# A change to a kernel

A Trainium2 kernel in Tile. Each change is traced through the code before it is run; then its result is given, and at the end why.

## The inputs

From the reference program:

~~~python
D_MODEL = 2048
BATCH = 1
SEQ = 256
DEPTH = 1
A_HEADS = 8
A_HEAD_DIM = 128
A_WIDTH = A_HEADS * A_HEAD_DIM
CHUNK = 128
B_HEADS = 8
B_HEAD_DIM = 128
B_WIDTH = B_HEADS * B_HEAD_DIM
Q_BLOCK = 128
IN_WIDTH = 2 * A_WIDTH + 3 * B_WIDTH + 2 * D_MODEL
N_EXPERTS = 16
N_GROUPS = 4
EXPERTS_PER_GROUP = N_EXPERTS // N_GROUPS
TOP_K = 2
GROUP_SCORE_K = 2
D_EXPERT = 1024
EXPERT_BLOCK = 128
PLE_DIM = 256
ALPHA = (2 * DEPTH) ** 0.25
DEEPNORM_BETA = (8 * DEPTH) ** -0.25
LN_EPS = 1e-5
kernel_name = "hybrid_gmlp_stickbreak_moe_deepnorm"
_drawn_inputs = setup_inputs
def setup_inputs(seed: int = 0) -> dict:
    key = jax.random.key(seed)
    ks = jax.random.split(key, 24)
    def nrm(k, shape, scale):
        return jax.random.normal(k, shape, jnp.float32) * scale
    return {
        "x": nrm(ks[0], (BATCH, SEQ, D_MODEL), 1.0),
        "p": nrm(ks[1], (DEPTH, BATCH, SEQ, PLE_DIM), 1.0),
        "w_in": nrm(ks[2], (DEPTH, D_MODEL, IN_WIDTH), D_MODEL ** -0.5),
        "gmlp_ln_g": 1.0 + nrm(ks[3], (DEPTH, A_WIDTH), 0.02),
        "gmlp_ln_b": nrm(ks[4], (DEPTH, A_WIDTH), 0.02),
        "gmlp_ws": nrm(ks[5], (DEPTH, A_HEADS, CHUNK, CHUNK), CHUNK ** -0.5),
        "gmlp_bs": 1.0 + nrm(ks[6], (DEPTH, A_HEADS, CHUNK), 0.02),
        "w_out_a": nrm(ks[7], (DEPTH, A_WIDTH, D_MODEL), A_WIDTH ** -0.5),
        "w_out_b": nrm(ks[8], (DEPTH, B_WIDTH, D_MODEL), B_WIDTH ** -0.5),
        "w_o": nrm(ks[9], (DEPTH, D_MODEL, D_MODEL), D_MODEL ** -0.5 * DEEPNORM_BETA),
        "ln1_g": 1.0 + nrm(ks[10], (DEPTH, D_MODEL), 0.02),
        "ln1_b": nrm(ks[11], (DEPTH, D_MODEL), 0.02),
        "router_w": nrm(ks[12], (D_MODEL, N_EXPERTS), D_MODEL ** -0.5),
        "router_bias": nrm(ks[13], (N_EXPERTS,), 0.01),
        "exp_w_gate": nrm(ks[14], (DEPTH, N_EXPERTS, D_MODEL, D_EXPERT), D_MODEL ** -0.5),
        "exp_w_up": nrm(ks[15], (DEPTH, N_EXPERTS, D_MODEL, D_EXPERT), D_MODEL ** -0.5),
        "exp_w_down": nrm(ks[16], (DEPTH, N_EXPERTS, D_EXPERT, D_MODEL), D_EXPERT ** -0.5 * DEEPNORM_BETA),
        "ple_w_gate": nrm(ks[17], (DEPTH, D_MODEL, D_MODEL), D_MODEL ** -0.5),
        "ple_w_proj": nrm(ks[18], (DEPTH, PLE_DIM, D_MODEL), PLE_DIM ** -0.5 * DEEPNORM_BETA),
        "ln2_g": 1.0 + nrm(ks[19], (DEPTH, D_MODEL), 0.02),
        "ln2_b": nrm(ks[20], (DEPTH, D_MODEL), 0.02),
    }
def setup_inputs(seed=0):
    import zlib
    import numpy as np
    out = dict(_drawn_inputs(seed))
    spreads = {}
    factors = {'gmlp_ln_g': 15.434, 'gmlp_ln_b': 12.765, 'gmlp_bs': 5.784, 'ln2_g': 8.471, 'ln2_b': 8.358}
    for name, (base, spread) in spreads.items():
        noise = np.random.default_rng([zlib.crc32(name.encode()), seed]).standard_normal(out[name].shape)
        drawn = base * np.exp(spread * noise) if base else spread * noise
        out[name] = jnp.asarray(drawn.astype(out[name].dtype))
    for name, factor in factors.items():
        out[name] = (out[name] * factor).astype(out[name].dtype)
    return out
~~~

## The kernel

This version passes the check below. Parts that the changes do not touch are left out, as marked.

~~~python
from collections import deque
from contextlib import ExitStack
import concourse.bass as bass
import concourse.tile as tile
from concourse import mybir
from concourse._compat import with_exitstack
F32 = mybir.dt.float32
F32R = mybir.dt.float32r
I32 = mybir.dt.int32
BF = mybir.dt.bfloat16
AF = mybir.ActivationFunctionType
OP = mybir.AluOpType
AX = mybir.AxisListType
PSUM = bass.MemoryType.PSUM
T = 256
D = 2048
DC = 16
NH = 8
NE = 16
NG = 4
CAP = 64
ALPHA = 2.0 ** 0.25
EPS = 1e-5
SCALE = 128.0 ** -0.5
NB = 12
PLE0 = 6
@with_exitstack
def trunk(ctx, tc, I, out):
    nc = tc.nc
    PE, ACT, DVE, POOL, SP = nc.tensor, nc.scalar, nc.vector, nc.gpsimd, nc.sync
    consts = ctx.enter_context(tc.tile_pool(name="consts", bufs=1))
    big = ctx.enter_context(tc.tile_pool(name="big", bufs=NB))
    tp = ctx.enter_context(tc.tile_pool(name="tp", bufs=5))
    psum = ctx.enter_context(tc.tile_pool(name="psum", bufs=4, space=PSUM))
    ctx.enter_context(tc.manual_schedule())
    live = [0]
    def B(name, dt=F32):
        assert live[0] < NB, name
        live[0] += 1
        return big.tile([128, 4096], dt, name=name, tag="big")
    def free(n=1):
        live[0] -= n
    def S(name, dt=F32):
        return tp.tile([128, 512], dt, name=name, tag="t")
    def MM():
        return psum.tile([128, 512], F32, name="mm", tag="mm")
    def AUX():
        return psum.tile([128, 512], F32, name="aux", tag="aux")
    def C(name, shape, dt=F32):
        return consts.tile(shape, dt, name=name)
    loads = []
    tiles = {}
    state = {"next": 0, "reserve": 0, "ahead": 12}
    def spec(key, parts):
        loads.append((key, parts))
    w_in, w_oa, w_ob, w_o = I["w_in"], I["w_out_a"], I["w_out_b"], I["w_o"]
    def spec_in(kind, i, base):
        spec((kind, i), [(slice(0, 4096), w_in[base + i].rearrange("p c f -> p (c f)"))])
    for i in range(4):
        spec_in("vb", i, 16)
# ... lines 61 to 67 left out
    for i in range(8):
        spec_in("ga", i, 20)
        spec_in("gb", i, 28)
        spec(("ab", i), [(slice(0, 2048), w_oa[i].rearrange("p c f -> p (c f)")),
                         (slice(2048, 4096), w_ob[i].rearrange("p c f -> p (c f)"))])
    for i in range(8):
        spec(("wo", i), [(slice(0, 4096), w_o[i].rearrange("p c f -> p (c f)"))])
    wg, wu, wd = I["exp_w_gate"], I["exp_w_up"], I["exp_w_down"]
    def spec_ple(i):
        spec(("ple", i), [(slice(0, 4096), I["ple_w_gate"][i].rearrange("p c f -> p (c f)"))])
    def gu_src(w, e, i):
        return w[e].rearrange("(c p) f -> p c f", p=128)[:, 4 * i:4 * i + 4, :]
    def d_src(e, i):
        return wd[e].rearrange("(c p) f -> p c f", p=128)[:, 2 * i:2 * i + 2, :]
    def d_cols(e, o, n):
        return wd[e].rearrange("(c p) f -> p c f", p=128)[:, :, o:o + n]
    def spec_exp(e):
        for i in range(4):
            spec(("eg", e, i), [(None, gu_src(wg, e, i), 4)])
            spec(("eu", e, i), [(None, gu_src(wu, e, i), 4)])
        for i in range(4):
            if e < NE - 1:
                spec(("ed", e, i), [(None, d_src(e, i), 2)])
            else:
                n = 256 if i < 3 else 128
                spec(("ed", e, i), [(None, d_cols(e, h * 1024 + i * 256 + o, n), 8, (2 * o // n + h) * 8 * n, n)
                                    for o in range(0, 256, n) for h in range(2)])
    for e in range(NE):
        spec_exp(e)
        if e == PLE0 - 1:
            spec(("wp", 0), [(None, I["ple_w_proj"].rearrange("(c p) d -> p c d", p=128), 2)])
        if 0 <= e - PLE0 < 8:
            spec_ple(e - PLE0)
    def keep(n=1):
        state["reserve"] += n
    def BR(name):
        keep(-1)
        return B(name)
    def load_one():
        key, parts = loads[state["next"]]
        t = B("w")
        for p in parts:
            if p[0] is None:
                d = t if len(p) == 3 else t[:, p[3]:p[3] + 8 * p[4]]
                SP.dma_start(d.rearrange("p (c f) -> p c f", c=p[2]), p[1])
            else:
                SP.dma_start(t[:, p[0]], p[1])
        tiles[key] = t
        state["next"] += 1
        state["out"] = state.get("out", 0) + 1
    def prefetch():
        while (state["next"] < len(loads) and live[0] + state["reserve"] < NB
               and state.get("out", 0) < state["ahead"]):
            load_one()
    def take(key):
        while key not in tiles:
            load_one()
        return tiles.pop(key)
    def done():
        free()
        state["out"] -= 1
        prefetch()
    bg = deque()
    def pop_bg(n=1):
        for _ in range(n):
            if bg:
                f = bg.popleft()
                if f:
                    f()
    def drain():
        while bg:
            bg.popleft()()
    ACT_TABLE = "natural_log_exp_and_others"
# ... lines 141 to 157 left out
    POOL.iota(jp, pattern=[[1, 128]], base=0, channel_multiplier=-1, allow_small_or_imprecise_dtypes=True)
    ident = C("ident", [128, 128])
    DVE.tensor_scalar(ident, jp, 0.0, None, op0=OP.is_equal)
    tail = C("tail", [128, 128])
    DVE.tensor_scalar(tail, jp, 0.0, None, op0=OP.is_le)
    capm = C("capm", [128, 128])
    DVE.tensor_scalar(capm, jp, 0.0, None, op0=OP.is_gt)
    before = C("before", [128, 128], BF)
    DVE.tensor_copy(before, capm)
    DVE.tensor_scalar(capm, capm, 4.0e30, -1.0e30, op0=OP.mult, op1=OP.add)
    ones = C("ones", [128, 128])
# ... lines 169 to 171 left out
    slots = C("slots", [128, 2, 64])
    POOL.iota(slots, pattern=[[0, 2], [1, 64]], base=1, channel_multiplier=0, allow_small_or_imprecise_dtypes=True)
# ... lines 174 to 184 left out
    def xsplit(c):
        s = slice(c * 256, (c + 2) * 256)
        h = xh[:, c:c + 2, :].rearrange("p c t -> p (c t)")
        ACT.activation(h, xr[:, s], AF.Copy)
        DVE.tensor_sub(xl[:, c:c + 2, :].rearrange("p c t -> p (c t)"), xr[:, s], h.bitcast(F32))
# ... lines 190 to 196 left out
    def plan(keys):
        for k in keys:
            for p in range(8):
                psplit["list"].append((k, p))
# ... lines 201 to 219 left out
    LA = 3
    def next_piece():
        while len(pieces) <= LA and psplit["i"] < len(psplit["list"]):
            split_next()
        return pieces.popleft()
# ... lines 225 to 250 left out
    def block(f, ops_h, ops_l):
        ps = MM()
        for p in range(8):
            f(ps, p, ops_h, ops_l, p == 0, p == 7, 2 * p)
        return ps
# ... lines 256 to 263 left out
    hs = {}
# ... lines 265 to 279 left out
        hs[h] = (zs, l)
    def att2(h):
        zs, l = hs[h]
        su = AUX()
        PE.matmul(su[:, 0:256], tail, l[:, 0:256], start=True, stop=False, skip_group_check=True)
        PE.matmul(su[:, 128:256], ones, l[:, 256:384], start=False, stop=True, skip_group_check=True)
        PE.matmul(su[:, 256:384], tail, l[:, 256:384], start=True, stop=True, skip_group_check=True)
        DVE.tensor_sub(zs[:, 0:384], zs[:, 0:384], su[:, 0:384])
        ACT.activation(zs[:, 0:384], zs[:, 0:384], AF.Exp)
    def att3(h):
        a, _ = hs.pop(h)
        o = AUX()
        PE.matmul(o[:, 0:256], vbv[:, 0, 0, h * 128:(h + 1) * 128], a[:, 0:256], start=True, stop=False,
                  skip_group_check=True)
        PE.matmul(o[:, 128:256], vbv[:, 0, 1, h * 128:(h + 1) * 128], a[:, 256:384], start=False, stop=True,
                  skip_group_check=True)
        ACT.activation(obx[:, 0, h, :], o[:, 0:256], AF.Copy)
        DVE.tensor_sub(obx[:, 1, h, :], o[:, 0:256], obx[:, 0, h, :].bitcast(F32))
    def att_bg(h0):
        h1 = h0 + 1
        bg.extend([lambda: att1(h0), lambda: att1(h1), lambda: att2(h0), lambda: att2(h1),
                   lambda: att3(h0), lambda: att3(h1)])
    for i in range(4):
        ps = block(xs_piece, xh, xl)
        DVE.tensor_copy(vbv[:, 0, :, i * 256:(i + 1) * 256], ps.rearrange("p (a f) -> p a f", a=2))
    for i in range(4):
        ps = block(ws_piece, xh, xl)
        ACT.activation(qk[:, 0, 2 * i:2 * i + 2, :].rearrange("p h t -> p (h t)"), ps, AF.Copy, scale=SCALE)
        ps = block(ws_piece, xh, xl)
# ... lines 309 to 312 left out
        ps = block(xs_piece, xh, xl)
# ... lines 314 to 326 left out
    POOL.affine_select(wsT, wsT, pattern=[[0, NH], [1, 128]], compare_op=OP.is_ge, fill=0.0, base=0,
                       channel_multiplier=-1)
# ... lines 329 to 334 left out
    def v_gelu(a, k):
        vv = v[:, a, k * 512:(k + 1) * 512]
        ACT.activation(vv, vv, AF.Gelu_apprx_tanh)
    def v_stats():
        for a in range(2):
            for k in range(2):
                DVE.bn_stats(vst[:, a, k, :], v[:, a, k * 512:(k + 1) * 512])
        for a in range(2):
            DVE.bn_aggr(vmv[:, a, :], vst[:, a, :, :])
        DVE.tensor_scalar(vrs, vmv[:, :, 1], EPS, None, op0=OP.add)
        POOL.tensor_tensor(vrs, vrs, half, op=OP.pow)
    def v_norm(a, k):
        ks = slice(k * 512, (k + 1) * 512)
        vv = v[:, a, ks]
        DVE.tensor_scalar(vv, vv, vmv[:, a, 0:1], vrs[:, a:a + 1], op0=OP.subtract, op1=OP.mult)
        DVE.tensor_mul(vv, vv, lng[:, ks])
        DVE.tensor_add(vv, vv, lnb[:, ks])
    two = [(a, k) for a in range(2) for k in range(2)]
    bg.extend([lambda a=a, k=k: v_gelu(a, k) for a, k in two])
    bg.append(v_stats)
    bg.extend([lambda a=a, k=k: v_norm(a, k) for a, k in two])
    for i in range(4):
        ps = block(ws_piece, xh, xl)
        ACT.activation(uT[:, 2 * i:2 * i + 2, :].rearrange("p h t -> p (h t)"), ps, AF.Gelu_apprx_tanh)
    def gate(h):
        f = AUX()
        for a in range(2):
            PE.matmul(f[:, a * 128:(a + 1) * 128], v[:, a, h * 128:(h + 1) * 128], wsT[:, h, :],
                      start=True, stop=True)
        y = S("y")
        DVE.tensor_tensor(y[:, 0:256].rearrange("p (a t) -> p a t", a=2),
                          f[:, 0:256].rearrange("p (a t) -> p a t", a=2),
                          bsB[:, h:h + 1, :].to_broadcast([128, 2, 128]), op=OP.add)
        DVE.tensor_mul(y[:, 0:256], y[:, 0:256], uT[:, h, :])
        ACT.activation(yax[:, 0, h, :], y[:, 0:256], AF.Copy)
        DVE.tensor_sub(yax[:, 1, h, :], y[:, 0:256], yax[:, 0, h, :].bitcast(F32))
    drain()
    for h in range(NH):
        bg.append(lambda h=h: gate(h))
    mixh = mixl = None
    for i in range(8):
# ... lines 376 to 381 left out
        if i == 0:
            drain()
            free(2)
            mixh = B("mixh", F32R).rearrange("p (c t) -> p c t", c=DC)
            mixl = B("mixl", F32R).rearrange("p (c t) -> p c t", c=DC)
        for k, src in ((0, yax), (1, obx)):
            ps = MM()
            for p in range(4):
                ws_piece(ps, p, src[:, 0], src[:, 1], p == 0, p == 3, 2 * p)
            DVE.tensor_mul(sg[k], sg[k], ps)
        POOL.tensor_add(sg[0], sg[0], sg[1])
        mh = mixh[:, 2 * i:2 * i + 2, :].rearrange("p c t -> p (c t)")
        ml = mixl[:, 2 * i:2 * i + 2, :].rearrange("p c t -> p (c t)")
        ACT.activation(mh, sg[0], AF.Copy)
        DVE.tensor_sub(ml, sg[0], mh.bitcast(F32))
    free(4)
    x1 = B("x1").rearrange("p (a d) -> p a d", a=2)
    SP.dma_start(x1, I["x"].rearrange("(a p) d -> p a d", p=128))
    gc = C("gc", [128, 2, DC])
    SP.dma_start(gc[:, 0, :], I["ln1_gT"])
    SP.dma_start(gc[:, 1, :], I["ln1_bT"])
    rw = S("rw").rearrange("p (c e) -> p c e", c=DC)
    DVE.memset(rw, 0.0)
    SP.dma_start(rw[:, :, 0:NE], I["router_w"])
    rb = C("rb", [128, NE])
    SP.dma_start(rb, I["router_bias"].to_broadcast([128, NE]))
    lst = C("lst", [128, 2, 8, 6])
    lmv = C("lmv", [128, 2, 2])
    lrs = C("lrs", [128, 2])
    lnm = C("lnm", [128, 2])
    for i in range(8):
        ps = block(xs_piece, mixh, mixl)
        xb = x1[:, :, i * 256:(i + 1) * 256]
        DVE.scalar_tensor_tensor(xb, xb, ALPHA, ps.rearrange("p (a f) -> p a f", a=2), op0=OP.mult, op1=OP.add)
        for a in range(2):
            DVE.bn_stats(lst[:, a, i, :], x1[:, a, i * 256:(i + 1) * 256])
    free(3)
    xg0 = B("xg")
    prefetch()
    for a in range(2):
        DVE.bn_aggr(lmv[:, a, :], lst[:, a, :, :])
    DVE.tensor_scalar(lrs, lmv[:, :, 1], EPS, None, op0=OP.add)
    POOL.tensor_tensor(lrs, lrs, half, op=OP.pow)
    def busy(n):
        ps = AUX()
        for _ in range(n):
            PE.matmul(ps, ones_b, ones_b[:, None, :].to_broadcast([128, 4, 128]), start=True, stop=True)
    busy(13)
    def transposed(pr, dst):
        ps = AUX()
        for j in range(2):
            c = 2 * pr + j
            for a in range(2):
                PE.transpose(ps[:, j * T + a * 128:j * T + (a + 1) * 128], x1[:, a, c * 128:(c + 1) * 128], ident)
        c = 2 * pr
        ACT.activation(dst[:, 0, :], ps[:, 0:T], AF.Identity, scale=gc[:, 0, c:c + 1], bias=gc[:, 1, c:c + 1])
        c = 2 * pr + 1
        DVE.tensor_scalar(dst[:, 1, :], ps[:, T:2 * T], gc[:, 0, c:c + 1], gc[:, 1, c:c + 1],
                          op0=OP.mult, op1=OP.add)
    rps = AUX()
    def route_mm(pr, xt):
        for j in range(2):
            c = 2 * pr + j
            g = c % 4
            PE.matmul(rps[32 * g:32 * g + 32, 0:T], rw[:, c, :], xt[:, j, :], start=(c < 4), stop=(c >= 12),
                      skip_group_check=True, tile_position=(0, 32 * g))
    DVE.scalar_tensor_tensor(lnm, lmv[:, :, 0], -1.0, lrs, op0=OP.mult, op1=OP.mult)
    for q in range(4):
        qs = slice(q * 512, (q + 1) * 512)
        DVE.tensor_scalar(x1[:, 0, qs], x1[:, 0, qs], lmv[:, 0, 0:1], lrs[:, 0:1], op0=OP.subtract, op1=OP.mult)
        ACT.activation(x1[:, 1, qs], x1[:, 1, qs], AF.Identity, scale=lrs[:, 1:2], bias=lnm[:, 1:2])
    xts = {}
    for pr in range(8):
        xts[pr] = S("xt").rearrange("p (c t) -> p c t", c=2)
        transposed(pr, xts[pr])
        if pr % 2 == 1 and pr > 1:
            route_mm(pr - 3, xts[pr - 3])
            route_mm(pr - 2, xts[pr - 2])
    route_mm(6, xts[6])
    route_mm(7, xts[7])
    def r3(name, *shape):
        return C(name, [128, *shape])
    lt = S("lt")
    DVE.tensor_copy(lt[:, 0:256], rps[:, 0:256])
    busy(2)
    lg = AUX()
    for a in range(2):
        PE.transpose(lg[:, a * 128:(a + 1) * 128], lt[:, a * 128:(a + 1) * 128], ident)
    busy(16)
    logit = r3("logit", 2, NE)
    DVE.tensor_reduce(logit, lg[:, 0:256].rearrange("p (a g e) -> p a e g", a=2, g=4)[:, :, 0:NE, :], axis=AX.X,
                      op=OP.add)
    aff = r3("aff", 2, NE)
    ACT.activation(aff, logit, AF.Sigmoid)
    sel = r3("sel", 2, NE)
    DVE.tensor_tensor(sel, aff, rb[:, None, :].to_broadcast([128, 2, NE]), op=OP.add)
    sg4 = sel.rearrange("p a (g e) -> p (a g) e", g=NG)
    cmpt = S("cmpt")[:, 0:256].rearrange("p (k a i j) -> p k a i j", k=2, a=8, i=4)
    gt, eq = cmpt[:, 0], cmpt[:, 1]
    sj = sg4[:, :, None, :].to_broadcast([128, 8, 4, 4])
    se = sg4[:, :, :, None].to_broadcast([128, 8, 4, 4])
    pair = r3("pair", 8, 6)
    gs = r3("gs", 2, NG)
    gm = r3("gm", 2)
    gk = r3("gk", 2, NG)
    A = r3("A", 2, NE)
# ... lines 488 to 492 left out
    DVE.tensor_tensor(gt, sj, se, op=OP.is_gt)
    DVE.tensor_reduce(gs.rearrange("p a g -> p (a g)"), pair, axis=AX.X, op=OP.max)
    DVE.tensor_tensor(eq, sj, se, op=OP.is_equal)
    DVE.tensor_reduce(gm, gs, axis=AX.X, op=OP.max)
    DVE.tensor_tensor(eq, eq, low[:, None, :, :].to_broadcast([128, 8, 4, 4]), op=OP.mult)
    DVE.tensor_tensor(gk, gs, gm[:, :, None].to_broadcast([128, 2, NG]), op=OP.is_equal)
    DVE.tensor_tensor(gt, gt, eq, op=OP.add)
    DVE.tensor_tensor(gk, gk, gidx[:, None, :].to_broadcast([128, 2, NG]), op=OP.mult)
    DVE.tensor_reduce(A4, gt, axis=AX.X, op=OP.add)
    DVE.tensor_reduce(gm, gk, axis=AX.X, op=OP.max)
# ... lines 503 to 509 left out
    pos = r3("pos", 2, NE)
# ... lines 511 to 513 left out
    PE.matmul(cnt[:, 0:NE], ones_b, Ab[:, 0, :], start=True, stop=False)
    PE.matmul(cnt[:, 0:NE], ones_b, Ab[:, 1, :], start=False, stop=True)
    wA = r3("wA", 2, NE)
    ws = r3("ws", 2)
    cmax = C("cmax", [128, 1])
    cmi = C("cmi", [128, 1], I32)
    def weights():
        DVE.tensor_mul(wA, aff, A)
        DVE.tensor_reduce(ws, wA, axis=AX.X, op=OP.add)
        DVE.reciprocal(ws, ws)
        DVE.tensor_tensor(wA, wA, ws[:, :, None].to_broadcast([128, 2, NE]), op=OP.mult)
        DVE.tensor_reduce(cmax, cnt[:, 0:NE], axis=AX.X, op=OP.max)
        DVE.tensor_copy(cmi, cmax)
    grp = {}
    back = {}
    long = {}
    def onehot(g, xg):
        P = S("P").rearrange("p (a e s) -> p a e s", a=2, e=4)
        es = slice(4 * g, 4 * g + 4)
        for a in range(2):
            DVE.tensor_tensor(P[:, a], slots[:, 0:1, :].to_broadcast([128, 4, CAP]),
                              pos[:, a, es, None].to_broadcast([128, 4, CAP]), op=OP.is_equal)
        grp[g] = (P.rearrange("p a e s -> p a (e s)"), xg.rearrange("p (c s) -> p c s", c=DC))
    def weighted(e):
        if not long.get("misc"):
            long["misc"] = BR("misc").rearrange("p (i f) -> p i f", i=8)
            long["pT"] = long["misc"][:, 7, :].rearrange("p (c t) -> p c t", c=2)
            SP.dma_start(long["pT"], I["pT"])
        W = long["misc"][:, 2, :].rearrange("p (a e k s) -> p a e k s", a=2, e=2, k=2)
        PT = long["misc"][:, (e // 2) % 2, :]
        ps = AUX()
        for k in range(2):
            for a in range(2):
                DVE.tensor_scalar(W[:, a, k], slots, pos[:, a, e + k:e + k + 1], wA[:, a, e + k:e + k + 1],
                                  op0=OP.is_equal, op1=OP.mult)
                PE.transpose(ps[:, k * T + a * 128:k * T + (a + 1) * 128],
                             W[:, a, k].rearrange("p k s -> p (k s)"), ident)
        ACT.activation(PT, ps, AF.Copy)
        back[e] = PT[:, 0:T]
        back[e + 1] = PT[:, T:2 * T]
    def gather(g, cp):
        P, xg = grp[g]
        ps = AUX()
        for j in range(2):
            c = 2 * cp + j
            for a in range(2):
                PE.matmul(ps[:, j * 256:(j + 1) * 256], x1[:, a, c * 128:(c + 1) * 128], P[:, a, :],
                          start=(a == 0), stop=(a == 1))
        for j in range(2):
            c = 2 * cp + j
            if j == 0:
                ACT.activation(xg[:, c, :], ps[:, 0:256], AF.Identity, scale=gc[:, 0, c:c + 1], bias=gc[:, 1, c:c + 1])
            else:
                DVE.tensor_scalar(xg[:, c, :], ps[:, 256:512], gc[:, 0, c:c + 1], gc[:, 1, c:c + 1],
                                  op0=OP.mult, op1=OP.add)
    def keep_T(pr):
        if pr == 0:
            long["x1T"] = BR("x1T").rearrange("p (c t) -> p c t", c=DC)
        transposed(pr, long["x1T"][:, 2 * pr:2 * pr + 2, :])
    def residual(q, a):
        ps = AUX()
        for j in range(4):
            PE.transpose(ps[:, j * 128:(j + 1) * 128], long["x1T"][:, 4 * q + j, a * 128:(a + 1) * 128], ident)
        xb = long["acc"][:, a, q * 512:(q + 1) * 512]
        DVE.scalar_tensor_tensor(xb, ps, ALPHA, xb, op0=OP.mult, op1=OP.add)
    def ple(i):
# ... lines 580 to 585 left out
        for a in range(2):
            for c in range(2):
                PE.matmul(pw[:, a * 256:(a + 1) * 256], long["pT"][:, c, a * 128:(a + 1) * 128], long["wp"][:, c, cs],
                          start=(c == 0), stop=(c == 1))
        ps = MM()
        for c in range(DC):
            for a in range(2):
                PE.matmul(ps[:, a * 256:(a + 1) * 256], x1T[:, c, a * 128:(a + 1) * 128], w[:, c, :],
                          start=(c == 0 and a == 0), stop=(c == DC - 1), skip_group_check=True)
            if c % 8 == 7:
                pop_bg()
        s = S("s")
        ACT.activation(s, ps, AF.Sigmoid)
        DVE.tensor_mul(s, s, pw)
        POOL.tensor_add(long["acc"][:, :, cs], long["acc"][:, :, cs], s.rearrange("p (a f) -> p a f", a=2))
        done()
        if i == 7:
            free(2)
    def mm_gu(ps, x, w, c):
        for hf in range(2):
            PE.matmul(ps[64 * hf:64 * hf + 64, :], x, w[:, hf * 512:(hf + 1) * 512],
                      start=(c == 0), stop=(c == DC - 1), skip_group_check=True, tile_position=(0, 64 * hf))
    def hidden(pg, pu, late=None):
        s = S("s")
        ACT.activation(s, pg, AF.Sigmoid)
        DVE.tensor_mul(s, s, pg)
        DVE.tensor_mul(s, s, pu)
        while late:
            late.popleft()()
        ps = AUX()
        for j in range(4):
            PE.transpose(ps[:, j * 128:(j + 1) * 128], s[:, j * 128:(j + 1) * 128], ident)
        hT = S("hT")
        DVE.tensor_copy(hT, ps)
        return hT.rearrange("p (j k s) -> p j k s", j=4, k=2)
    def mm_d(py, hT, w, fc):
        for b in range(2):
            for hf in range(2):
                PE.matmul(py[b][64 * hf:64 * hf + 64, :], hT[:, fc % 4, fc // 4, :],
                          w[:, hf * 1024 + b * 512:hf * 1024 + b * 512 + 512],
                          start=(fc == 0), stop=(fc == 7), skip_group_check=True, tile_position=(0, 64 * hf))
    turn = [0]
    def evac(py):
        y = []
        for p in py:
            y.append(long["misc"][:, 3 + turn[0] % 4, :])
            turn[0] += 1
            ACT.activation(y[-1], p, AF.Copy)
        return y
    def combine_unit(y, PT, first, a, b):
        pss = []
        for hf in range(2):
            ps = AUX()
            PE.matmul(ps, PT[64 * hf:64 * hf + 64, a * 128:(a + 1) * 128],
                      y[b][64 * hf:64 * hf + 64, :], start=True, stop=True, tile_position=(64 * hf, 0))
            pss.append(ps)
        for hf in range(2):
            o = hf * 1024 + b * 512
            xb = long["acc"][:, a, o:o + 512]
            if first:
                DVE.tensor_copy(xb, pss[hf])
            else:
                DVE.tensor_add(xb, xb, pss[hf])
    def combine(y, PT, first=False):
        for b in range(2):
            for a in range(2):
                combine_unit(y, PT, first, a, b)
    def gate_up(e, xg):
        pg, pu = MM(), MM()
        for i in range(4):
            for ps, key in ((pg, "eg"), (pu, "eu")):
                w = take((key, e, i)).rearrange("p (c f) -> p c f", c=4)
                for j in range(4):
                    mm_gu(ps, xg[:, 4 * i + j, :], w[:, j, :], 4 * i + j)
                done()
                pop_bg()
        return hidden(pg, pu, late)
    late = deque()
    def expert(e, xg):
        hT = gate_up(e, xg)
        py = [MM(), MM()]
        for i in range(4):
            w = take(("ed", e, i)).rearrange("p (c f) -> p c f", c=2)
            for j in range(2):
                mm_d(py, hT, w[:, j, :], 2 * i + j)
            done()
            pop_bg()
        y = evac(py)
        def scatter():
            if e == 0:
                long["acc"] = BR("acc").rearrange("p (a d) -> p a d", a=2)
            combine(y, back[e], first=(e == 0))
        if e == NE - 2:
            bg.extend([lambda a=a, b=b: combine_unit(y, back[e], False, a, b) for b in range(2) for a in range(2)])
        else:
            late.append(scatter)
    def last_expert(e, xg):
        hT = gate_up(e, xg)
        PT = back[e]
        todo = deque()
        k = 0
        for i, n in ((0, 256), (1, 256), (2, 256), (3, 128), (3, 128)):
            if k < 4:
                w = take(("ed", e, i))
            wb = w[:, (k - i) * 2048:(k - i) * 2048 + 16 * n].rearrange("p (h c f) -> p h c f", h=2, c=8)
            py = MM()
            for fc in range(8):
                for hf in range(2):
                    PE.matmul(py[64 * hf:64 * hf + 64, 0:n], hT[:, fc % 4, fc // 4, :], wb[:, hf, fc, :],
                              start=(fc == 0), stop=(fc == 7), skip_group_check=True, tile_position=(0, 64 * hf))
            y = long["misc"][:, 3 + k % 4, 0:n]
            ACT.activation(y, py[:, 0:n], AF.Copy)
            def scatter(k=k, n=n, y=y, o=i * 256 + (k - i) * 128):
                pss = {}
                for a in range(2):
                    for hf in range(2):
                        ps = pss[a, hf] = AUX()
                        PE.matmul(ps[:, 0:n], PT[64 * hf:64 * hf + 64, a * 128:(a + 1) * 128],
                                  y[64 * hf:64 * hf + 64, :], start=True, stop=True, tile_position=(64 * hf, 0))
                for a in range(2):
                    for hf in range(2):
                        xb = long["acc"][:, a, hf * 1024 + o:hf * 1024 + o + n]
                        DVE.tensor_add(xb, xb, pss[a, hf][:, 0:n])
                        DVE.bn_stats(fst[:, a, 2 * k + hf, :], xb)
            todo.append(scatter)
            if len(todo) > 1:
                todo.popleft()()
            k += 1
        todo.popleft()()
    def overflow():
        most = nc.values_load(cmi[0:1, 0:1], min_val=0, max_val=T)
        with tc.If(most > CAP):
            with tc.For_i(0, NE, 1) as e:
                ce = C("ce", [128, 2, 2])
                one = bass.ds(e, 1)
                for k, src in enumerate((pos, wA)):
                    DVE.tensor_copy(ce[:, k, :, None], src[:, :, one])
                ow = B("ow").rearrange("p (k f) -> p k f", k=4)
                xg = ow[:, 3, :].rearrange("p (c s) -> p c s", c=DC)
                with tc.For_i(1, T // CAP, 1):
                    DVE.tensor_scalar(ce[:, 0, :], ce[:, 0, :], -float(CAP), None, op0=OP.add)
                    P = S("oP")[:, 0:128].rearrange("p (a s) -> p a s", a=2)
                    W = S("oW")[:, 0:256].rearrange("p (a s) -> p a s", a=2)
                    for a in range(2):
                        DVE.tensor_scalar(P[:, a, :], slots[:, 0, :], ce[:, 0, a:a + 1], None, op0=OP.is_equal)
                        DVE.tensor_scalar(W[:, a, :].rearrange("p (k s) -> p k s", k=2), slots, ce[:, 0, a:a + 1],
                                          ce[:, 1, a:a + 1], op0=OP.is_equal, op1=OP.mult)
                    ps = AUX()
                    for a in range(2):
                        PE.transpose(ps[:, a * 128:(a + 1) * 128], W[:, a, :], ident)
                    PT = S("oPT")
                    DVE.tensor_copy(PT[:, 0:T], ps[:, 0:T])
                    for c in range(DC):
                        ps = AUX()
                        for a in range(2):
                            PE.matmul(ps[:, 0:64], x1[:, a, c * 128:(c + 1) * 128], P[:, a, :],
                                      start=(a == 0), stop=(a == 1))
                        DVE.tensor_scalar(xg[:, c, :], ps[:, 0:64], gc[:, 0, c:c + 1], gc[:, 1, c:c + 1],
                                          op0=OP.mult, op1=OP.add)
                    pg, pu = MM(), MM()
                    n = 0
                    for c in range(DC):
                        for p, w in ((pg, wg), (pu, wu)):
                            SP.dma_start(ow[:, n % 3, :], w[one].rearrange("o (c p) f -> p (o c) f", p=128)[:, c, :])
                            mm_gu(p, xg[:, c, :], ow[:, n % 3, :], c)
                            n += 1
                    hT = hidden(pg, pu)
                    py = [MM(), MM()]
                    for fc in range(8):
                        for hf in range(2):
                            SP.dma_start(ow[:, n % 3, :], wd[one].rearrange("o (c p) f -> p (o c) f", p=128)[
                                :, fc, hf * 1024:(hf + 1) * 1024])
                            for b in range(2):
                                PE.matmul(py[b][64 * hf:64 * hf + 64, :], hT[:, fc % 4, fc // 4, :],
                                          ow[:, n % 3, b * 512:(b + 1) * 512], start=(fc == 0), stop=(fc == 7),
                                          skip_group_check=True, tile_position=(0, 64 * hf))
                            n += 1
                    combine(evac(py), PT)
                free()
    fst = C("fst", [128, 2, 10, 6])
    fmv = C("fmv", [128, 2, 2])
    frs = C("frs", [128, 3, 2])
    onehot(0, xg0)
    gather(0, 0)
    gather(0, 1)
    bg.extend([lambda cp=cp: gather(0, cp) for cp in range(2, 7)])
    bg.append(lambda: (gather(0, 7), keep(2), weights()))
    bg.append(None)
    bg.extend([lambda: weighted(0), lambda: weighted(2)])
    gb2 = None
    nxt = {}
    def start(g):
        onehot(g, BR("xg"))
    for e in range(NE):
        g = e // 4
        if e % 4 == 1 and g > 0:
            bg.append(lambda g=g: weighted(4 * g + 2))
        if g < 3:
            if e % 4 == 1:
                bg.append(lambda g=g: start(g + 1))
                bg.extend([lambda cp=cp, g=g: gather(g + 1, cp) for cp in range(3)])
            if e % 4 == 2:
                bg.extend([lambda cp=cp, g=g: gather(g + 1, cp) for cp in range(3, 6)])
            if e % 4 == 3:
                bg.extend([lambda cp=cp, g=g: gather(g + 1, cp) for cp in range(6, 8)])
                bg.append(lambda g=g: weighted(4 * g + 4))
        if e == 4:
            bg.extend([lambda pr=pr: keep_T(pr) for pr in range(8)])
        if e == 5:
            bg.extend([lambda q=q, a=a: residual(q, a) for q in range(4) for a in range(2)])
        if e == NE - 2:
            rows = BR("rows")
            SP.dma_start(rows[0:1, 0:D], I["ln2_g"])
            SP.dma_start(rows[0:1, D:2 * D], I["ln2_b"])
            keep(2)
        if e == NE - 1:
            keep(-1)
            overflow()
            gb2 = BR("gb2").rearrange("p (k d) -> p k d", k=2)
            for k in range(2):
                POOL.partition_broadcast(gb2[:, k, :], rows[0:1, k * D:(k + 1) * D], channels=128)
        P, xg = grp[g]
        xge = xg[:, :, (e % 4) * 64:(e % 4 + 1) * 64]
        if e < NE - 1:
            expert(e, xge)
        else:
            last_expert(e, xge)
        if e in (0, 3, 4, 8, 12):
            keep()
        if e % 4 == 3:
            drain()
            free()
        if 0 <= e - PLE0 < 8:
            ple(e - PLE0)
    for a in range(2):
        DVE.bn_aggr(fmv[:, a, :], fst[:, a, :, :])
    DVE.tensor_scalar(frs[:, 0, :], fmv[:, :, 1], EPS, None, op0=OP.add)
    POOL.tensor_tensor(frs[:, 1, :], frs[:, 0, :], half, op=OP.pow)
    DVE.scalar_tensor_tensor(frs[:, 2, :], fmv[:, :, 0], -1.0, frs[:, 1, :], op0=OP.mult, op1=OP.mult)
    n = 0
    for q in range(4):
        for a in range(2):
            qs = slice(q * 512, (q + 1) * 512)
            xb = long["acc"][:, a, qs]
            ACT.activation(xb, xb, AF.Identity, scale=frs[:, 1, a:a + 1], bias=frs[:, 2, a:a + 1])
            DVE.tensor_mul(xb, xb, gb2[:, 0, qs])
            (POOL if n in (1, 3, 5) else DVE).tensor_add(xb, xb, gb2[:, 1, qs])
            SP.dma_start(out[a * 128:(a + 1) * 128, qs], xb)
            n += 1
def _lay(inputs):
    import numpy as np
    a = {k: np.asarray(v) for k, v in inputs.items()}
    def cols(w, c, n):
        return w.reshape(c, 128, n, 256).transpose(2, 1, 0, 3)
    d = {
        "x": a["x"][0],
        "xT": a["x"][0].reshape(T, DC, 128).transpose(2, 1, 0),
        "pT": a["p"][0, 0].reshape(T, 2, 128).transpose(2, 1, 0),
        "w_in": cols(a["w_in"][0], DC, 36),
        "w_out_a": cols(a["w_out_a"][0], 8, 8),
        "w_out_b": cols(a["w_out_b"][0], 8, 8),
        "w_o": cols(a["w_o"][0], DC, 8),
        "ple_w_gate": cols(a["ple_w_gate"][0], DC, 8),
        "ple_w_proj": a["ple_w_proj"][0],
        "gmlp_ws": a["gmlp_ws"][0].transpose(2, 0, 1),
        "gmlp_bs": a["gmlp_bs"].reshape(1, 1024),
        "gmlp_ln_g": a["gmlp_ln_g"],
        "gmlp_ln_b": a["gmlp_ln_b"],
        "ln1_g": a["ln1_g"],
        "ln1_b": a["ln1_b"],
        "ln1_gT": a["ln1_g"].reshape(DC, 128).T,
        "ln1_bT": a["ln1_b"].reshape(DC, 128).T,
        "ln2_g": a["ln2_g"],
        "ln2_b": a["ln2_b"],
        "router_w": a["router_w"].reshape(DC, 128, NE).transpose(1, 0, 2),
        "router_bias": a["router_bias"].reshape(1, NE),
        "exp_w_gate": a["exp_w_gate"][0],
        "exp_w_up": a["exp_w_up"][0],
        "exp_w_down": a["exp_w_down"][0],
    }
    return {k: np.ascontiguousarray(v) for k, v in d.items()}
def kernel(**inputs):
# ... lines 868 to 872 left out
    I = {k: nc.dram_tensor(f"in_{k}_dram", v.shape, mybir.dt.from_np(v.dtype), kind="ExternalInput").ap()
         for k, v in d.items()}
    out = nc.dram_tensor("out_0_dram", (T, D), F32, kind="ExternalOutput").ap()
# ... lines 876 to 880 left out
~~~

## The check

Each version is built for the chip and then run in the instruction-level simulator with its race detector on. The run must end, and the outputs must be finite and agree with the reference within bounds. A version can fail by a data race, a semaphore race, a deadlock, NaN or inf, wrong values, a read of memory that it has not written, or a refusal by the build. The simulator fills memory that was never written with NaN and refuses most reads of bytes that still belong to an earlier tile. Tile gives a tile its slot at its first write; tiles of one tag take their slots in the order in which the code first writes them, while other ready work may be reordered; a deadlock over slots is found when the kernel is built.

## Change 1, to the kernel above

~~~diff
--- before.py
+++ after.py
@@ -75,6 +75,8 @@
     wg, wu, wd = I["exp_w_gate"], I["exp_w_up"], I["exp_w_down"]
     def spec_ple(i):
         spec(("ple", i), [(slice(0, 4096), I["ple_w_gate"][i].rearrange("p c f -> p (c f)"))])
+    def wv(w, e):
+        return w[e].rearrange("(c p) f -> p c f", p=128)
     def gu_src(w, e, i):
         return w[e].rearrange("(c p) f -> p c f", p=128)[:, 4 * i:4 * i + 4, :]
     def d_src(e, i):
@@ -82,7 +84,10 @@
     def d_cols(e, o, n):
         return wd[e].rearrange("(c p) f -> p c f", p=128)[:, :, o:o + n]
     def spec_exp(e):
-        for i in range(4):
+        for i in range(8 if e == 0 else 0):
+            spec(("gu", e, i), [(None, wv(w, e)[:, 2 * i:2 * i + 2, :], 2, k * 2048, 256)
+                                for k, w in enumerate((wg, wu))])
+        for i in range(4 if e else 0):
             spec(("eg", e, i), [(None, gu_src(wg, e, i), 4)])
             spec(("eu", e, i), [(None, gu_src(wu, e, i), 4)])
         for i in range(4):
@@ -405,6 +410,9 @@
     SP.dma_start(rw[:, :, 0:NE], I["router_w"])
     rb = C("rb", [128, NE])
     SP.dma_start(rb, I["router_bias"].to_broadcast([128, NE]))
+    rwg = S("rwg").rearrange("p (c e) -> p c e", c=DC)
+    rbias = C("rbias", [128, 1])
+    DVE.memset(rbias, 0.0)
     lst = C("lst", [128, 2, 8, 6])
     lmv = C("lmv", [128, 2, 2])
     lrs = C("lrs", [128, 2])
@@ -415,6 +423,8 @@
         DVE.scalar_tensor_tensor(xb, xb, ALPHA, ps.rearrange("p (a f) -> p a f", a=2), op0=OP.mult, op1=OP.add)
         for a in range(2):
             DVE.bn_stats(lst[:, a, i, :], x1[:, a, i * 256:(i + 1) * 256])
+        if i == 4:
+            DVE.tensor_tensor(rwg, rw, gc[:, 0, :, None].to_broadcast([128, DC, 32]), op=OP.mult)
     free(3)
     xg0 = B("xg")
     prefetch()
@@ -426,7 +436,6 @@
         ps = AUX()
         for _ in range(n):
             PE.matmul(ps, ones_b, ones_b[:, None, :].to_broadcast([128, 4, 128]), start=True, stop=True)
-    busy(13)
     def transposed(pr, dst):
         ps = AUX()
         for j in range(2):
@@ -443,17 +452,42 @@
         for j in range(2):
             c = 2 * pr + j
             g = c % 4
-            PE.matmul(rps[32 * g:32 * g + 32, 0:T], rw[:, c, :], xt[:, j, :], start=(c < 4), stop=(c >= 12),
-                      skip_group_check=True, tile_position=(0, 32 * g))
+            PE.matmul(rps[32 * g:32 * g + 32, 0:T], rwg[:, c, :], xt[:, j * T:(j + 1) * T], start=(c < 4),
+                      stop=(c >= 12), skip_group_check=True, tile_position=(0, 32 * g))
     DVE.scalar_tensor_tensor(lnm, lmv[:, :, 0], -1.0, lrs, op0=OP.mult, op1=OP.mult)
-    for q in range(4):
-        qs = slice(q * 512, (q + 1) * 512)
-        DVE.tensor_scalar(x1[:, 0, qs], x1[:, 0, qs], lmv[:, 0, 0:1], lrs[:, 0:1], op0=OP.subtract, op1=OP.mult)
-        ACT.activation(x1[:, 1, qs], x1[:, 1, qs], AF.Identity, scale=lrs[:, 1:2], bias=lnm[:, 1:2])
+    def norm_d(q, a):
+        xb = x1[:, a, q * 512:(q + 1) * 512]
+        DVE.tensor_scalar(xb, xb, lmv[:, a, 0:1], lrs[:, a:a + 1], op0=OP.subtract, op1=OP.mult)
+    def norm_a(q, a):
+        xb = x1[:, a, q * 512:(q + 1) * 512]
+        ACT.activation(xb, xb, AF.Identity, scale=lrs[:, a:a + 1], bias=lnm[:, a:a + 1])
+    rbp = AUX()
+    for c in range(DC):
+        PE.matmul(rbp[0:32, 0:1], rw[:, c, :], gc[:, 1, c:c + 1], start=(c == 0), stop=(c == DC - 1))
+    DVE.tensor_copy(rbias[0:32, :], rbp[0:32, 0:1])
+    busy(10)
+    norm_d(0, 0)
+    norm_a(0, 1)
+    norm_d(1, 0)
+    norm_a(1, 1)
     xts = {}
     for pr in range(8):
-        xts[pr] = S("xt").rearrange("p (c t) -> p c t", c=2)
-        transposed(pr, xts[pr])
+        ps = MM()
+        for j in range(2):
+            c = 2 * pr + j
+            for a in range(2):
+                PE.transpose(ps[:, j * T + a * 128:j * T + (a + 1) * 128], x1[:, a, c * 128:(c + 1) * 128], ident)
+        xts[pr] = S("xt")
+        if pr % 2 == 0:
+            ACT.activation(xts[pr], ps, AF.Copy)
+        else:
+            DVE.tensor_copy(xts[pr], ps)
+        if pr == 1:
+            norm_d(2, 0)
+            norm_a(2, 1)
+        if pr == 3:
+            norm_d(3, 0)
+            norm_d(3, 1)
         if pr % 2 == 1 and pr > 1:
             route_mm(pr - 3, xts[pr - 3])
             route_mm(pr - 2, xts[pr - 2])
@@ -462,7 +496,7 @@
     def r3(name, *shape):
         return C(name, [128, *shape])
     lt = S("lt")
-    DVE.tensor_copy(lt[:, 0:256], rps[:, 0:256])
+    DVE.tensor_scalar(lt[:, 0:256], rps[:, 0:256], rbias, None, op0=OP.add)
     busy(2)
     lg = AUX()
     for a in range(2):
@@ -534,21 +568,27 @@
             DVE.tensor_tensor(P[:, a], slots[:, 0:1, :].to_broadcast([128, 4, CAP]),
                               pos[:, a, es, None].to_broadcast([128, 4, CAP]), op=OP.is_equal)
         grp[g] = (P.rearrange("p a e s -> p a (e s)"), xg.rearrange("p (c s) -> p c s", c=DC))
+    def spread(e):
+        W = S("W").rearrange("p (a e k s) -> p a e k s", a=2, e=2, k=2)
+        for k in range(2):
+            for a in range(2):
+                DVE.tensor_scalar(W[:, a, k], slots, pos[:, a, e + k:e + k + 1], wA[:, a, e + k:e + k + 1],
+                                  op0=OP.is_equal, op1=OP.mult)
+        back[e] = W
     def weighted(e):
         if not long.get("misc"):
             long["misc"] = BR("misc").rearrange("p (i f) -> p i f", i=8)
             long["pT"] = long["misc"][:, 7, :].rearrange("p (c t) -> p c t", c=2)
             SP.dma_start(long["pT"], I["pT"])
-        W = long["misc"][:, 2, :].rearrange("p (a e k s) -> p a e k s", a=2, e=2, k=2)
+        W = back[e]
         PT = long["misc"][:, (e // 2) % 2, :]
         ps = AUX()
         for k in range(2):
             for a in range(2):
-                DVE.tensor_scalar(W[:, a, k], slots, pos[:, a, e + k:e + k + 1], wA[:, a, e + k:e + k + 1],
-                                  op0=OP.is_equal, op1=OP.mult)
                 PE.transpose(ps[:, k * T + a * 128:k * T + (a + 1) * 128],
                              W[:, a, k].rearrange("p k s -> p (k s)"), ident)
         ACT.activation(PT, ps, AF.Copy)
+        back[e, "W"] = W
         back[e] = PT[:, 0:T]
         back[e + 1] = PT[:, T:2 * T]
     def gather(g, cp):
@@ -605,18 +645,24 @@
         for hf in range(2):
             PE.matmul(ps[64 * hf:64 * hf + 64, :], x, w[:, hf * 512:(hf + 1) * 512],
                       start=(c == 0), stop=(c == DC - 1), skip_group_check=True, tile_position=(0, 64 * hf))
-    def hidden(pg, pu, late=None):
+    def hidden(pg, pu, late=None, fill=0):
         s = S("s")
-        ACT.activation(s, pg, AF.Sigmoid)
-        DVE.tensor_mul(s, s, pg)
-        DVE.tensor_mul(s, s, pu)
+        hT = S("hT")
+        ps = AUX()
+        for k in range(2):
+            ks = slice(k * 256, (k + 1) * 256)
+            ACT.activation(s[:, ks], pg[:, ks], AF.Sigmoid)
+            DVE.tensor_mul(s[:, ks], s[:, ks], pg[:, ks])
+            DVE.tensor_mul(s[:, ks], s[:, ks], pu[:, ks])
         while late:
             late.popleft()()
-        ps = AUX()
-        for j in range(4):
-            PE.transpose(ps[:, j * 128:(j + 1) * 128], s[:, j * 128:(j + 1) * 128], ident)
-        hT = S("hT")
-        DVE.tensor_copy(hT, ps)
+        if fill:
+            busy(fill)
+        for k in range(2):
+            for j in range(2 * k, 2 * k + 2):
+                PE.transpose(ps[:, j * 128:(j + 1) * 128], s[:, j * 128:(j + 1) * 128], ident)
+            ks = slice(k * 256, (k + 1) * 256)
+            (DVE.tensor_copy if k else ACT.copy)(hT[:, ks], ps[:, ks])
         return hT.rearrange("p (j k s) -> p j k s", j=4, k=2)
     def mm_d(py, hT, w, fc):
         for b in range(2):
@@ -652,6 +698,15 @@
                 combine_unit(y, PT, first, a, b)
     def gate_up(e, xg):
         pg, pu = MM(), MM()
+        for i in range(8 if e == 0 else 0):
+            w = take(("gu", e, i)).rearrange("p (k c f) -> p k c f", k=2, c=2)
+            for k, ps in enumerate((pg, pu)):
+                for j in range(2):
+                    mm_gu(ps, xg[:, 2 * i + j, :], w[:, k, j, :], 2 * i + j)
+            done()
+            pop_bg()
+        if e == 0:
+            return hidden(pg, pu, fill=6)
         for i in range(4):
             for ps, key in ((pg, "eg"), (pu, "eu")):
                 w = take((key, e, i)).rearrange("p (c f) -> p c f", c=4)
@@ -676,12 +731,13 @@
                 long["acc"] = BR("acc").rearrange("p (a d) -> p a d", a=2)
             combine(y, back[e], first=(e == 0))
         if e == NE - 2:
+            bg.append(lambda: last_slots(NE - 1))
             bg.extend([lambda a=a, b=b: combine_unit(y, back[e], False, a, b) for b in range(2) for a in range(2)])
         else:
             late.append(scatter)
     def last_expert(e, xg):
         hT = gate_up(e, xg)
-        PT = back[e]
+        PT, PO = back[e], back["PO"]
         todo = deque()
         k = 0
         for i, n in ((0, 256), (1, 256), (2, 256), (3, 128), (3, 128)):
@@ -693,25 +749,58 @@
                 for hf in range(2):
                     PE.matmul(py[64 * hf:64 * hf + 64, 0:n], hT[:, fc % 4, fc // 4, :], wb[:, hf, fc, :],
                               start=(fc == 0), stop=(fc == 7), skip_group_check=True, tile_position=(0, 64 * hf))
-            y = long["misc"][:, 3 + k % 4, 0:n]
-            ACT.activation(y, py[:, 0:n], AF.Copy)
+            yt = S("ys", F32R)
+            y = [yt[:, 0:n], yt[:, 256:256 + n]]
+            if n == 256:
+                ACT.activation(y[0], py[:, 0:n], AF.Copy, scale=wcol)
+                DVE.scalar_tensor_tensor(y[1], py[:, 0:n], wcol, y[0].bitcast(F32), op0=OP.mult, op1=OP.subtract)
+            else:
+                y = long["misc"][:, k, 0:n]
+                ACT.activation(y, py[:, 0:n], AF.Copy)
             def scatter(k=k, n=n, y=y, o=i * 256 + (k - i) * 128):
                 pss = {}
                 for a in range(2):
                     for hf in range(2):
                         ps = pss[a, hf] = AUX()
-                        PE.matmul(ps[:, 0:n], PT[64 * hf:64 * hf + 64, a * 128:(a + 1) * 128],
-                                  y[64 * hf:64 * hf + 64, :], start=True, stop=True, tile_position=(64 * hf, 0))
+                        hs, ts = slice(64 * hf, 64 * hf + 64), slice(a * 128, (a + 1) * 128)
+                        if n == 256:
+                            for j in range(2):
+                                PE.matmul(ps[:, 0:n], PO[hs, ts], y[j][hs, :], start=(j == 0), stop=(j == 1),
+                                          tile_position=(64 * hf, 0))
+                        else:
+                            PE.matmul(ps[:, 0:n], PT[hs, ts], y[hs, :], start=True, stop=True,
+                                      tile_position=(64 * hf, 0))
+                cut = []
                 for a in range(2):
                     for hf in range(2):
-                        xb = long["acc"][:, a, hf * 1024 + o:hf * 1024 + o + n]
+                        o2 = hf * 1024 + o
+                        xb = long["acc"][:, a, o2:o2 + n]
                         DVE.tensor_add(xb, xb, pss[a, hf][:, 0:n])
                         DVE.bn_stats(fst[:, a, 2 * k + hf, :], xb)
+                        cut.append((xb, gb2[:, 0, o2:o2 + n]))
+                return cut
             todo.append(scatter)
             if len(todo) > 1:
-                todo.popleft()()
+                gain(todo.popleft()())
             k += 1
-        todo.popleft()()
+        return todo.popleft()()
+    def gain(cut):
+        for xb, g in cut:
+            DVE.tensor_mul(xb, xb, g)
+    wcol = C("wcol", [128, 1])
+    def last_slots(e):
+        W = back[e - 1, "W"]
+        ps = AUX()
+        for a in range(2):
+            PE.matmul(ps[:, 0:1], W[:, a, 1].rearrange("p k s -> p (k s)"), ones[:, 0:1], start=(a == 0), stop=(a == 1))
+        DVE.tensor_copy(wcol, ps[:, 0:1])
+        for a in range(2):
+            DVE.tensor_scalar(W[:, a, 1], slots, pos[:, a, e:e + 1], None, op0=OP.is_equal)
+        ps = AUX()
+        for a in range(2):
+            PE.transpose(ps[:, a * 128:(a + 1) * 128], W[:, a, 1].rearrange("p k s -> p (k s)"), ident)
+        back["PO"] = S("PO", F32R)
+        ACT.activation(back["PO"][:, 0:T], ps[:, 0:T], AF.Copy)
     def overflow():
         most = nc.values_load(cmi[0:1, 0:1], min_val=0, max_val=T)
         with tc.If(most > CAP):
@@ -765,21 +854,24 @@
     fst = C("fst", [128, 2, 10, 6])
     fmv = C("fmv", [128, 2, 2])
     frs = C("frs", [128, 3, 2])
+    pair2 = C("pair2", [128, 2, 2])
+    DVE.memset(pair2, 1.0)
     onehot(0, xg0)
     gather(0, 0)
     gather(0, 1)
+    weights()
+    spread(0)
     bg.extend([lambda cp=cp: gather(0, cp) for cp in range(2, 7)])
-    bg.append(lambda: (gather(0, 7), keep(2), weights()))
-    bg.append(None)
-    bg.extend([lambda: weighted(0), lambda: weighted(2)])
-    gb2 = None
+    bg.append(lambda: (gather(0, 7), keep(2)))
+    bg.extend([lambda: spread(2), lambda: weighted(0), lambda: weighted(2)])
+    gb2 = cut = rows = None
     nxt = {}
     def start(g):
         onehot(g, BR("xg"))
     for e in range(NE):
         g = e // 4
         if e % 4 == 1 and g > 0:
-            bg.append(lambda g=g: weighted(4 * g + 2))
+            bg.extend([lambda g=g: spread(4 * g + 2), None, lambda g=g: weighted(4 * g + 2)])
         if g < 3:
             if e % 4 == 1:
                 bg.append(lambda g=g: start(g + 1))
@@ -788,7 +880,7 @@
                 bg.extend([lambda cp=cp, g=g: gather(g + 1, cp) for cp in range(3, 6)])
             if e % 4 == 3:
                 bg.extend([lambda cp=cp, g=g: gather(g + 1, cp) for cp in range(6, 8)])
-                bg.append(lambda g=g: weighted(4 * g + 4))
+                bg.extend([lambda g=g: spread(4 * g + 4), None, lambda g=g: weighted(4 * g + 4)])
         if e == 4:
             bg.extend([lambda pr=pr: keep_T(pr) for pr in range(8)])
         if e == 5:
@@ -797,6 +889,7 @@
             rows = BR("rows")
             SP.dma_start(rows[0:1, 0:D], I["ln2_g"])
             SP.dma_start(rows[0:1, D:2 * D], I["ln2_b"])
+            SP.dma_start(rows[1:2, 0:D], I["ln2_b"])
             keep(2)
         if e == NE - 1:
             keep(-1)
@@ -809,7 +902,7 @@
         if e < NE - 1:
             expert(e, xge)
         else:
-            last_expert(e, xge)
+            cut = last_expert(e, xge)
         if e in (0, 3, 4, 8, 12):
             keep()
         if e % 4 == 3:
@@ -821,17 +914,39 @@
         DVE.bn_aggr(fmv[:, a, :], fst[:, a, :, :])
     DVE.tensor_scalar(frs[:, 0, :], fmv[:, :, 1], EPS, None, op0=OP.add)
     POOL.tensor_tensor(frs[:, 1, :], frs[:, 0, :], half, op=OP.pow)
-    DVE.scalar_tensor_tensor(frs[:, 2, :], fmv[:, :, 0], -1.0, frs[:, 1, :], op0=OP.mult, op1=OP.mult)
-    n = 0
-    for q in range(4):
-        for a in range(2):
-            qs = slice(q * 512, (q + 1) * 512)
-            xb = long["acc"][:, a, qs]
-            ACT.activation(xb, xb, AF.Identity, scale=frs[:, 1, a:a + 1], bias=frs[:, 2, a:a + 1])
-            DVE.tensor_mul(xb, xb, gb2[:, 0, qs])
-            (POOL if n in (1, 3, 5) else DVE).tensor_add(xb, xb, gb2[:, 1, qs])
-            SP.dma_start(out[a * 128:(a + 1) * 128, qs], xb)
-            n += 1
+    gain(cut)
+    nm = frs[:, 2, :]
+    DVE.scalar_tensor_tensor(nm, fmv[:, :, 0], -1.0, frs[:, 1, :], op0=OP.mult, op1=OP.mult)
+    for a in range(2):
+        DVE.tensor_copy(pair2[:, a, 0:1], nm[:, a:a + 1])
+    ps = AUX()
+    for a in range(2):
+        PE.transpose(ps[0:2, a * 128:(a + 1) * 128], pair2[:, a, :], ident)
+    lh = S("lh")
+    ACT.activation(lh[0:2, 0:T], ps[0:2, 0:T], AF.Copy)
+    units = [(q, a) for q in range(4) for a in range(2)]
+    pcs = {}
+    for n, (q, a) in enumerate(units):
+        if n < 2:
+            continue
+        pcs[n] = MM() if n % 2 else AUX()
+        PE.matmul(pcs[n], lh[0:2, a * 128:(a + 1) * 128], rows[0:2, q * 512:(q + 1) * 512], start=True, stop=True)
+    for n, (q, a) in enumerate(units):
+        qs = slice(q * 512, (q + 1) * 512)
+        xb = long["acc"][:, a, qs]
+        if n < 2:
+            c = S("c")
+            DVE.scalar_tensor_tensor(c, gb2[:, 0, qs], nm[:, a:a + 1], gb2[:, 1, qs], op0=OP.mult, op1=OP.add)
+        else:
+            c = pcs[n]
+        if n in (3, 5):
+            t = S("t")
+            ACT.activation(xb, xb, AF.Copy, scale=frs[:, 1, a:a + 1])
+            ACT.activation(t, c, AF.Copy)
+            POOL.tensor_add(xb, xb, t)
+        else:
+            DVE.scalar_tensor_tensor(xb, xb, frs[:, 1, a:a + 1], c, op0=OP.mult, op1=OP.add)
+        SP.dma_start(out[a * 128:(a + 1) * 128, qs], xb)
 def _lay(inputs):
     import numpy as np
     a = {k: np.asarray(v) for k, v in inputs.items()}
~~~

### Trace

1. Hunks in order.
- `spec_exp`: expert 0 gets eight `("gu",0,i)` loads, each two 2048-column halves of one "big" tile.
- Router: new `rwg` (tag t), `rbias` (consts), `rbp` (aux). `busy(13)` becomes `busy(10)`. Normalisation is split by quarter, transposes go to `MM()`, and `lt` adds `rbias`.
- `spread`/`weighted`: W moves from misc row 2 to an S tile, kept as `back[e,"W"]`.
- `hidden`: halves of 256 columns, with `fill`.
- `gate_up` has an expert 0 path. `last_slots`, `wcol` and `PO` are new. `last_expert` uses F32R `ys`, `gain` and a returned `cut`.
- Schedule: `weights()` moves earlier; `spread` and `None` entries join `bg`.
- `rows[1:2]` is loaded. The tail is rebuilt with `pair2`, `lh`, `pcs`, `c` and `t`.

2. Expert 0 loads. For k=1, `p[3]`=2048 and `p[4]`=256, so `d` is `t[:, 2048:4096]`. With c=2, f is 1024, matching `wv(w,e)[:, 2i:2i+2, :]`. The reader's `(k c f)` with k=2, c=2 gives the same bytes. Load count stays 8, and 8 `take`s meet 8 `done`s.

3. Does an expert 0 matmul read `xg` before its gather? Trip i reads c=2i and 2i+1, which is gather cp=i. Gathers 0 and 1 run first; the pop after trip 0 runs cp=2, and the pop after trip 5 runs cp=7. Trip 7 reads c=14,15, written two trips earlier. Pops 7 and 8 are `spread(2)` and `weighted(0)`. `keep(2)` is at pop 6 and `BR("misc")` at pop 8, the same positions as before, so the `live` count is unchanged.

4. Router algebra. `rwg` is `rw*g`, and `rbp` sums `rw[:,c,:]` against `gc[:,1,c]` over 16 chunks: the logits' beta part. `rbias` is zero in rows 32 to 127 by memset, and the later reduce over the four groups counts it once. `rwg` is written at i=4, after both `rw` and `gc` are loaded.

5. Is x1 normalised before each transpose? pr 0,1 read quarter 0; pr 2,3 quarter 1; pr 4,5 quarter 2; pr 6,7 quarter 3. Quarters 0 and 1 precede the loop, quarter 2 follows pr=1, quarter 3 follows pr=3. Both token halves are covered, `norm_d(3,1)` standing for the ACT form.

6. Tag t has five slots. In routing, `rw` ends with the `rbp` matmuls. At pr=3: `rwg` and xt0 to xt3, exactly five. `route_mm(0)` and `(1)` precede xt4, so slots return. At pr=5: `rwg` and xt2 to xt5, five again. `xs_piece` and `split_next` are partly left out, so their scratch is not judged.

7. Tag t in the experts. At start P0, W0, then W2 after P0's last gather. In `hidden`, `hT` is first written while `s` still feeds two transposes, so both are live: with P and W that is four. W14 lives from expert 13 to `last_slots` in expert 15, across `overflow`. Inside it: W14, oP, oW, oPT at most four; then W14, oPT, s, hT, four. Last expert: PO, hT, ys(k), ys(k-1), four. The `ys` tiles for k=3,4 are never written, so they take no slot at a first write.

8. `back` bookkeeping. `spread(14)`, `None`, `weighted(14)` enter at e=13, so `back[14,"W"]` exists. `last_slots(15)` first sums W over tokens against `ones[:,0:1]`, giving each slot's weight on partitions 64*hf+slot, since `slots` repeats its 64 values twice. It then overwrites W[:,a,1] with a 0/1 mask after the earlier transposes, which are tracked accesses of that tile. PO gets columns 0:256, and only those are read.

9. Are `last_slots` and the expert 14 scatters done before the statistics? Five `bg` entries meet eight pops in `gate_up(15)`, so `PO` exists when `back["PO"]` is looked up and acc is complete before `bn_stats`. Expert 5's queue grows to 15 against 12 pops; the rest runs in expert 6.

10. misc rows. Expert 14's evacuations have turn 28 and 29: rows 3 and 4. Overflow takes 5 and 6. The last expert writes rows 3 and 4 only at k=3,4, after those combines. Row 1 holds PT for expert 15 and stays.

11. F32R split. `y[0]` is rounded `py*wcol`, `y[1]` is the remainder; both multiply PO's exact 0/1 and sum in fp32 PSUM. The DVE remainder has one PSUM tensor input plus one SBUF input, legal. The two row tiles hf=0 and 1 use separate `AUX()` tiles, so no bank is shared. ACT takes a `[128,1]` scale; the Trainium skill describes pointer scale for ACTIVATE in general and notes special Copy operand handling without a prohibition.

12. PSUM in `hidden`: ACT reads half 0 of `ps` while PE could write half 1 in the same bank, and ACT and DVE both read `pg`. Is a collision open? Tile serialises any same-bank pair of two engines within one tensor, which closes it. `ps` is first written after `late` and `busy`, so it holds no slot early. Final `pcs`: three MM (3,5,7), three AUX (2,4,6), each within four.

13. Tail algebra. `gain` multiplies acc by gamma after each `bn_stats`; k=0 to 3 in the loop, k=4 through `cut`. `lh` row 0 is -mean*rstd, row 1 is the 1.0 from `memset(pair2)`. `rows[0:2, 0:2048]` is gamma over beta, both loaded by DMA. The product is gamma*nm+beta; then `xb*rstd + c` is the LayerNorm. Units 0,1 compute the same c from `gb2`. POOL adds only SBUF tiles.

14. Moved `weights()`: it reads `cnt`, `aff` and `A`, all written before `onehot`; `spread(0)` reads `wA` afterwards. Moving it earlier releases the `cnt` bank sooner. Consts grow by 24 data bytes (`rbias`, `wcol`, `pair2`); the total cannot be formed from the printed lines.

15. Weighing. No fault is found. The riskiest new access is W14 held in tag t through `overflow` and rewritten in `last_slots`; the count of four against `bufs=5` closes the slot question, and tile tracking closes the rewrite. Residual risk lies in the builder's view of a pointer scale with Copy, in SBUF space, and in unseen scratch use of tag t. The forecast is a pass.

Verdict before the run: it passes the check (chance of passing: 83 in 100).

### Result

The version deadlocked.

~~~text
DeadlockException: Deadlock detected!
Tile oP_10047 (needed by I-10017, BassTileConditionalBlock from kernel.py::806) is waiting for a slot of tag 't' of pool 'tp' (bufs=5); only 1 of that tag's slots is held (by W_9626), but this control-flow block can't start until as many are free as its body uses.
If the tiles on a line above must be live at the same time, raise bufs= for their tag or give some of them another tag.
  line 991, in kernel: with tile.TileContext(nc) as tc:
~~~

## Trying a fix

The message says that the conditional block of `overflow()` needs a slot of tag `t` for `oP_10047`, and that `W_9626` holds one. The block starts only when as many slots are free as its body uses. The body writes five tiles of that tag: `oP`, `oW`, `oPT`, `s` and `hT`. With `bufs=5` and one held, four are left, so the block evidently asks for five, although program order overlaps fewer. `spread(14)` writes the held W through `S("W")` during expert 13, and `last_slots(15)` uses it last, after `overflow()`. That tile choice in `spread` set the fault off. A repair can keep W outside tag `t` across the block. Row 2 of `misc` held W before and stands unused. Moving `last_slots` earlier would leave `PO` held instead; `bufs=6` costs space.

~~~diff
--- before.py
+++ after.py
@@ -570,5 +570,6 @@
         grp[g] = (P.rearrange("p a e s -> p a (e s)"), xg.rearrange("p (c s) -> p c s", c=DC))
     def spread(e):
-        W = S("W").rearrange("p (a e k s) -> p a e k s", a=2, e=2, k=2)
+        W = long["misc"][:, 2, :] if e == NE - 2 else S("W")
+        W = W.rearrange("p (a e k s) -> p a e k s", a=2, e=2, k=2)
         for k in range(2):
             for a in range(2):
~~~

`misc` exists long before `spread(14)`, and its rows 0, 1, 3 to 7 serve other data, so W survives there until `last_slots` without a slot of tag `t`. `PO` is first written after the block, so all five slots can be free at its start. No space is added. The remaining risk is a second fault that the deadlock hid, in the F32R tiles, the unwritten `ys` tiles or the rebuilt tail; a pass is likelier. Chance of passing: 82 in 100.

The patched version passed the check.

The pass confirms that keeping expert 14's W out of tag `t` removes the deadlock, and that neither the F32R tiles, the unwritten `ys` tiles nor the rebuilt tail hid a second fault in the check; the patched version was not run on a chip. The patch cures the fault. It gives up only the separate tag `t` tile for that W; row 2 of `misc` had no other printed user, so nothing waits on it longer.

## Why change 1 failed

The rule comes from the message: a control-flow block starts only when as many slots of a tag are free as its body uses. A tile whose last readers come after the block cannot give its slot back to let the block start, and this body's own tiles leave no slot to spare. In the kernel before the change W lay in `misc`, so no tag `t` tile had to cross the block.

On a chip. The build stops while the instructions are being ordered, so no program exists and nothing reaches a chip.

The trace in hindsight. Step 7 went wrong. It found the right object, "W14 lives from expert 13 to `last_slots` in expert 15, across `overflow`", then took the peak of simultaneous lifetimes, as for straight-line code. It was assumed, not checked, that the block asks only for that peak when it starts. The body's tiles and the queue position of `last_slots` are all printed, so the count of distinct tiles could have been made from the code. The rule that the whole block reserves its slots appears plainly only in the message, though a block scheduled as one unit hints at it.

Step 15 repeated the error by letting "the count of four against `bufs=5`" close the slot question. The other counts (pops, `misc` rows 3 to 6, `pcs` banks, 24 bytes of constants) hold on recount.

To carry over. When a change keeps a pool tile live across a `tc.If` or `tc.For_i` block, add it to the number of slots of that tag that the whole body uses, and compare the sum with `bufs`. The peak of simultaneous lifetimes in program order can be too low a count: here the body's five tiles of tag `t` took all five slots. The number of tiles can be too high a count where it exceeds `bufs`: this one writes more than four `aux` tiles with `bufs=4`, and it builds.
